# A change to a kernel

A Trainium2 kernel in Tile. Each change is traced through the code before it is run; then its result is given, and at the end why.

## The inputs

From the reference program:

~~~python
D_MODEL = 1024
BATCH = 1
SEQ = 256
DEPTH = 2
N_MEM = 256
D_MIX = D_MODEL
CONV_HEADS = 4
CONV_DIM = D_MIX // 4
CONV_WIDTH = 3
REC_HEADS = 4
REC_DIM = D_MIX // 2
REC_HEAD_DIM = REC_DIM // REC_HEADS
REC_EXPAND = 128
REC_FDIM = REC_HEADS * REC_EXPAND
CHUNK = 64
POOL_DIM = D_MIX - CONV_DIM - REC_DIM
POOL_WINDOWS = (2, 4, 8, 16)
POOL_GROUP = POOL_DIM // len(POOL_WINDOWS)
D_IN = 3 * CONV_DIM + 2 * REC_FDIM + 2 * REC_DIM + POOL_DIM
CA_HEADS = 4
CA_HEAD_DIM = D_MODEL // CA_HEADS
D_FF = 2816
ALPHA = (2.0 * DEPTH) ** 0.25
BETA = (8.0 * DEPTH) ** -0.25
LN_EPS = 1e-5
RMS_EPS = 1e-6
HEAD_DIM = 64
ROPE_THETA = 10000.0
EPS = 1e-6
Q_BLOCK = 128
A_HEADS = 4
MOBA_BLOCK = 256
MOBA_TOPK = 3
B_HEADS = 8
B_KV_HEADS = 2
WINDOW = 128
C_HEADS = 4
C_HALF = HEAD_DIM // 2
N_BRANCH = 3
CONV_W = 3
A_W = A_HEADS * HEAD_DIM
B_QW = B_HEADS * HEAD_DIM
B_KVW = B_KV_HEADS * HEAD_DIM
C_W = C_HEADS * HEAD_DIM
IN_COLS = sum(IN_SIZES)
_drawn_inputs = setup_inputs
def setup_inputs(seed=0):
    out = dict(first_inputs(seed))
    for name, value in second_inputs(seed + 1).items():
        if name != "x":
            out[name + "_2"] = value
    return out
def setup_inputs(seed=0):
    import zlib
    import numpy as np
    out = dict(_drawn_inputs(seed))
    spreads = {}
    factors = {'rec_norm_g': 8.0,
     'pool_scale': 8.0,
     'attn_norm_2': 2.759,
     'qn_a_2': 8.0,
     'kn_a_2': 8.0,
     'qn_b_2': 8.0,
     'kn_b_2': 8.0,
     'sinks_2': 5.985,
     'qn_c_2': 6.21,
     'kn_c_2': 5.924,
     'lam_k1_2': 6.246,
     'subln_2': 4.83,
     'mlp_norm_2': 3.692,
     'conv_b_2': 6.39}
    for name, (base, spread) in spreads.items():
        noise = np.random.default_rng([zlib.crc32(name.encode()), seed]).standard_normal(out[name].shape)
        drawn = base * np.exp(spread * noise) if base else spread * noise
        out[name] = __import__('jax').numpy.asarray(drawn.astype(out[name].dtype))
    for name, factor in factors.items():
        out[name] = (out[name] * factor).astype(out[name].dtype)
    return out
~~~

## The kernel

This version passes the check below. Parts that the changes do not touch are left out, as marked.

~~~python
from contextlib import ExitStack
import numpy as np
import concourse.bass as bass
import concourse.tile as tile
from concourse import mybir
from concourse.masks import make_identity
F32 = mybir.dt.float32
F32R = mybir.dt.float32r
U8 = mybir.dt.uint8
AF = mybir.ActivationFunctionType
OP = mybir.AluOpType
AX = mybir.AxisListType
PSUM = bass.MemoryType.PSUM
D = 1024
DEPTH = 2
DFF = 2816
NC_FF = DFF // 256
# ... lines 18 to 24 left out
def _slabs(w, kts=None):
    k, n = w.shape
    kts = list(range(k // 128)) if kts is None else list(kts)
    t = w.reshape(k // 128, 128, n // 512, 512)[kts]
    t = t.reshape(len(kts) // 2, 2, 128, n // 512, 512).transpose(3, 0, 2, 1, 4)
    return t.reshape(-1, 128, 1024)
# ... lines 31 to 39 left out
def _ffn_slabs(gate, up, down, depth):
    k = gate.shape[0]
    both = np.concatenate([gate.reshape(k, NC_FF, 1, 256), up.reshape(k, NC_FF, 1, 256)], axis=2)
    g = _slabs(both.reshape(k, NC_FF * 512)).reshape(NC_FF, 4, 128, 1024)
    d = down.reshape(NC_FF, 2, 128, 1024)
    return np.concatenate([(g if kind == "G" else d)[c] for kind, c in _ffn_order(depth)], axis=0)
def _qb_perm():
    cols = []
    for j in range(4):
        for h in (j, 4 + j):
            cols.extend(range(64 * h, 64 * h + 64))
    return np.array(cols)
# ... lines 52 to 54 left out
def _pack(i):
    f = np.float32
    a = {}
    w = []
    for l in range(DEPTH):
# ... lines 60 to 68 stand in the diff
    r = np.arange
    for l in range(DEPTH):
        wi = i["w_in_2"][l]
        comp = r(256).reshape(4, 2, 32).transpose(1, 0, 2).reshape(-1)
        head = np.concatenate([r(0, 512), r(512, 768), r(1280, 1536), qb, 1536 + comp, 1792 + comp])
        w.append(_slabs(wi[:, head]))
        w.append(_slabs256(wi[:, 2048:2304]))
        w.append(_slabs(wi[:, 2304:5376]))
        wp = np.concatenate([i["w_pb_2"][l][_qb_perm()], i["w_pa_2"][l], i["w_pc_2"][l]], axis=0)
        w.append(_slabs(wp))
        w.append(_slabs(i["w_out_2"][l]))
        w.append(_ffn_slabs(i["w_up_2"][l][:, :DFF], i["w_up_2"][l][:, DFF:], i["w_down_2"][l], MLP_DEPTH))
    a["w_stream"] = np.concatenate(w, axis=0)
    a["x"] = i["x"].reshape(2, 128, D)
    a["mem"] = i["mem"].reshape(2, 128, D)
    a["ln_gb"] = np.stack([i["ln_g"].reshape(DEPTH * 4, D), i["ln_b"].reshape(DEPTH * 4, D)], axis=1)
    def cols(v):
        return np.swapaxes(v.reshape(DEPTH, -1, 128), 1, 2)
    cw = i["conv_w"].reshape(DEPTH, 3, 2, 128).transpose(0, 3, 2, 1).reshape(DEPTH, 128, 6)
    a["cols1"] = np.concatenate([cw, cols(i["pool_scale"]), cols(i["rec_norm_g"])], axis=2)
    a["rec_lb"] = i["rec_lb"].reshape(DEPTH, 4, 128).transpose(2, 0, 1)
# ... lines 90 to 96 left out
    cv = np.concatenate([i["conv_w_2"], i["conv_b_2"][:, None, :]], axis=1)
    cv = cv.reshape(DEPTH, 4, 2, NC_FF, 2, 128).transpose(0, 5, 3, 2, 4, 1)
# ... lines 99 to 108 left out
    band = np.zeros((128, 4, 160), f)
# ... lines 110 to 138 left out
class Chain:
    def __init__(self, kern, gen):
        self.k, self.gen, self.ready, self.done = kern, gen, kern.t, False
    def step(self):
        k = self.k
        outer, k.mark = k.mark, k.t
        try:
            d = next(self.gen)
        except StopIteration:
            d, self.done = None, True
        if d is None or self.done:
# ... lines 150 to 154 left out
        else:
            self.ready = max(k.t, k.when[d.tensor.name])
# ... lines 157 to 160 left out
class Engine:
    def __init__(self, kern, key, eng):
        self.k, self.key, self.eng = kern, key, eng
    def __getattr__(self, name):
        fn = getattr(self.eng, name)
        def call(*args, **kw):
            r = fn(*args, **kw)
            self.k.issued(self.key, name, [a for a in list(args) + list(kw.values()) if hasattr(a, "tensor")],
                          kw.get("accum_out") is not None)
            return r
        return call
class Engines:
    def __init__(self, kern, nc):
        self.tensor = Engine(kern, "pe", nc.tensor)
        self.scalar = Engine(kern, "act", nc.scalar)
        self.vector = Engine(kern, "dve", nc.vector)
        self.gpsimd = Engine(kern, "pool", nc.gpsimd)
        self.sync = Engine(kern, "sp", nc.sync)
class Kernel:
# ... lines 180 to 185 stand in the diff
        self.tc, self.ins, self.out = tc, ins, out
        self.raw_nc = tc.nc
        self.nc = Engines(self, tc.nc)
        self.debug = debug
        self.nblocks = nblocks
        self.small = ctx.enter_context(tc.tile_pool(name="small", bufs=1))
        self.big = ctx.enter_context(tc.tile_pool(name="big", bufs=self.SLOTS))
        self.mid = ctx.enter_context(tc.tile_pool(name="mid", bufs=12))
        self.banks = ctx.enter_context(tc.tile_pool(name="banks", bufs=8, space=PSUM))
        ctx.enter_context(tc.manual_schedule())
        self.mark = 0.0
        self.free = dict.fromkeys(("pe", "act", "dve", "pool", "sp", "dma"), 0.0)
        self.when = {}
        self.read = {}
        self.by = {}
        self.psum = set()
# ... lines 202 to 205 left out
        self.nload = 0
        self.nprep = 0
        self.live = 0
        self.ring = 12
        self.nblk = 0
        self.used = 0
        self.half = ([], [])
# ... lines 213 to 218 stand in the diff
        return self.mid.tile([128, 512], dtype, tag="m", name=name)
    def tiny(self, shape, name, bufs=2, dtype=F32, tag=None):
        return self.small.tile(shape, dtype, tag=tag or name, name=name, bufs=bufs)
    def bank(self, name):
        t = self.banks.tile([128, 512], F32, tag="p", name=name)
        self.psum.add(t.tensor.name)
        return t
    @property
    def t(self):
        return self.free["pe"]
    @t.setter
    def t(self, v):
        self.free["pe"] = v
    def issued(self, key, name, aps, accum):
        names = [a.tensor.name for a in aps]
        start = self.free[key]
        if name == "dma_start":
            start = max(self.free["dma"], self.t, self.when.get(names[1], 0.0))
            size = 4e-6 * float(np.prod(aps[0].shape))
            self.free["dma"] = start + size / 0.33
            end = start + 2.0 + size / 0.33
            self.when[names[0]] = end
            return
        for n in names:
            if self.by.get(n) != key:
                start = max(start, self.when.get(n, 0.0))
        start = max(start, self.read.get(names[0], 0.0))
# ... lines 246 to 261 left out
        self.free[key] = end
        for n in names[1:]:
            self.read[n] = max(end, self.read.get(n, 0.0))
        end += self.LATENCY[key]
# ... lines 266 to 273 stand in the diff
            self.nload += 1
    def prep_one(self):
        nc = self.nc
        n = self.nprep
        self.load_more()
        hi, lo = self.b4("wh", F32R), self.b4("wl", F32R)
        raw = self.raw.pop(n)
        for e in ("act", "dve"):
            self.free[e] = max(self.free[e], self.t - 1.0)
        mark = self.mark
        nc.scalar.activation(hi, raw, AF.Copy)
        nc.vector.tensor_tensor(lo, raw, hi.bitcast(F32), OP.subtract)
        self.mark = mark
        self.blk[n] = (hi, lo)
        self.nprep += 1
        self.live += 1
        self.load_more()
    def prep_more(self):
        while self.nprep < self.nblocks and self.live < self.ring:
            spare = self.nprep - self.used
            if spare >= 5 and self.free["dve"] > self.t + 0.3:
                break
            self.prep_one()
    def take(self, k):
        b = list(range(self.nblk, self.nblk + k))
        self.nblk += k
        return b
    def spawn(self, gen):
        c = Chain(self, gen)
        self.chains.append(c)
        return c
# ... lines 305 to 316 left out
    def idle(self, until=None):
# ... lines 318 to 320 left out
        assert nxt, ("nothing left to wait for", self.pos, self.live, self.ring, self.nprep, self.nblocks)
# ... lines 322 to 352 left out
    def phase(self, a, b, free=False):
        assert len(a) == len(b)
        end = len(self.half[0]) + len(a)
        if free:
            end += 99
        self.ends.extend([end] * len(a))
        self.half[0].extend(a)
        self.half[1].extend(b)
# ... lines 361 to 407 left out
    def linear(self, xf, nchunk, blocks, done, deps=None):
        segs = []
        for c in range(nchunk):
            cell = {}
            def out(cell=cell):
                if "p" not in cell:
                    cell["p"] = self.bank("lin")
                return cell["p"]
            for s in range(2):
                units = [(blocks[4 * c + k // 2], 512 * (k % 2), 512, lambda k=k: xf(k), out, k == 0, k == 7)
                         for k in range(4 * s, 4 * s + 4)]
                post = (lambda c=c, cell=cell: done(c, cell.pop("p"))) if s else None
                segs.append(Seg(units, deps[s] if deps and c == 0 else None, post))
        return segs
    def transposes(self, src, n, k=None):
# ... lines 423 to 426 left out
    def split(self, xt, j0, ps, n):
        nc = self.nc
        xh = xt[:, 0, j0:j0 + n, :].rearrange("p a b -> p (a b)")
        xl = xt[:, 1, j0:j0 + n, :].rearrange("p a b -> p (a b)")
        nc.scalar.activation(xh, ps, AF.Copy)
        nc.vector.tensor_tensor(xl, ps, xh.bitcast(F32), OP.subtract)
    def split_scaled(self, xt, j0, ps, g, n):
# ... lines 434 to 437 left out
        xh = xt[:, 0, j0:j0 + n, :].rearrange("p a b -> p (a b)")
        xl = xt[:, 1, j0:j0 + n, :].rearrange("p a b -> p (a b)")
        nc.scalar.activation(xh, y, AF.Copy)
        nc.vector.tensor_tensor(xl, y, xh.bitcast(F32), OP.subtract)
    def new_xt(self, name):
        return [self.b4(name, F32R).rearrange("p (s k t) -> p s k t", s=2, k=4) for _ in range(2)]
    @staticmethod
    def xget(xt):
        return lambda k: (xt()[k // 4][:, 0, k % 4, :], xt()[k // 4][:, 1, k % 4, :])
    def rsqrt(self, v, n):
        self.nc.gpsimd.tensor_tensor(v, v, self.neghalf[:, :n], OP.pow)
    def to_xt(self, src, xt, q):
        tp = self.transposes(lambda j: src[:, 512 * q + 128 * j:512 * q + 128 * j + 128], 4)
# ... lines 451 to 461 stand in the diff
        nc.vector.memset(self.neghalf, -0.5)
        def const(key, shape, dtype=F32):
            t = sm.tile(shape, dtype, name=key)
# ... lines 465 to 502 stand in the diff
        nc.scalar.activation(t[:, 1:3], t[:, 1:3], AF.Exp)
        nc.vector.tensor_tensor(t[:, 3], t[:, 1], t[:, 2], OP.add)
        nc.vector.reciprocal(t[:, 3], t[:, 3])
        nc.vector.tensor_tensor(t[:, 1], t[:, 1], t[:, 3], OP.mult)
        nc.vector.tensor_tensor(t[:, 2], t[:, 2], t[:, 3], OP.mult)
        nc.vector.tensor_tensor(t[:, 4], t[:, 1], t[:, 2], OP.add)
        nc.vector.tensor_tensor(t[:, 4], t[:, 4], t[:, 1], OP.subtract)
        nc.vector.tensor_scalar(t[:, 5], t[:, 4], -1.0, 1.0, OP.mult, OP.add)
        self.lb, self.oml = t[:, 4], t[:, 5]
    def load_gb(self, idx):
# ... lines 513 to 519 stand in the diff
        nc = self.nc
        g, b = gb
        h = self.h[hf]
        r = self.b4("h")
        c = self.b4("lnc")
        v = self.tiny([128, 8], "lnv")
        s1, nm, sq, ve = v[:, 0:2], v[:, 2:3], v[:, 3:5], v[:, 5:6]
        sl = [slice(512 * j, 512 * j + 512) for j in range(2)]
        for j, s in enumerate(sl):
            nc.vector.scalar_tensor_tensor(r[:, s], h[:, s], ALPHA * scale, banks[j], OP.mult, OP.add,
                                           accum_out=s1[:, j:j + 1])
        nc.vector.tensor_scalar(nm, s1[:, 0:1], s1[:, 1:2], -1.0 / D, OP.add, OP.mult)
        for j, s in enumerate(sl):
            nc.scalar.activation(c[:, s], r[:, s], AF.Square, bias=nm, accum_out=sq[:, j:j + 1])
        for j, s in enumerate(sl):
            nc.vector.scalar_tensor_tensor(r[:, s], r[:, s], nm, g[:, s], OP.add, OP.mult)
        nc.vector.tensor_scalar(ve, sq[:, 0:1], sq[:, 1:2], 1.0 / D, OP.add, OP.mult)
        nc.vector.tensor_scalar(ve, ve, 1e-5 * scale * scale, None, OP.add)
# ... lines 538 to 546 left out
    def feed(self, hf, src, m, cols=None):
        nc = self.nc
        xt = self.xt[hf] = self.new_xt("x")
# ... lines 550 to 555 left out
        def rest():
            yield m[1]
            out(1)
            if cols is not None:
                rs = self.rs[hf] = self.tiny([128, 1], "rs", 4)
# ... lines 561 to 565 left out
        self.next[hf][1] = self.spawn(rest())
    def then(self, hf, gen):
        self.next[hf] = [None, None]
        self.next[hf][0] = self.spawn(gen)
# ... lines 570 to 580 left out
    def ffn_phase(self, hidden, finish, depth):
# ... lines 582 to 587 left out
        for hf in range(2):
# ... lines 589 to 596 left out
            for kind, c in order:
                bl = blocks[kind, c]
# ... lines 599 to 642 left out
    def ffn(self, idx, cols=None):
# ... lines 644 to 647 left out
    def mixer(self, l):
# ... lines 649 to 654 left out
            def f(c, ps):
                if c == 0:
                    zfq[hf] = self.b4("zfq")
                    nc.scalar.activation(zfq[hf][:, :512], ps, AF.Sigmoid)
                elif c == 1:
                    nc.scalar.activation(zfq[hf][:, 512:], ps, AF.Copy)
                    chains["s", hf] = self.spawn(self.scores(hf, l, zfq[hf]))
                elif c == 2:
                    vg[hf] = self.b4("vg")
                    nc.scalar.activation(vg[hf][:, :512], ps, AF.Copy)
                elif c == 3:
                    nc.scalar.activation(vg[hf][:, 512:], ps, AF.Sigmoid)
                    chains["r", hf] = self.spawn(self.recur(hf, l, chains, vg))
                elif c == 4:
                    zc[hf] = self.b4("zc")
                    nc.scalar.activation(zc[hf][:, :512], ps, AF.Copy)
                else:
                    nc.vector.tensor_tensor(zc[hf][:, 512:768], zc[hf][:, 256:512], ps[:, 0:256], OP.mult)
                    nc.scalar.activation(zc[hf][:, 768:1024], ps[:, 256:512], AF.Copy)
                    chains["c", hf] = self.spawn(self.conv_pool(hf, l, zc))
            return f
        bl = self.take(24)
# ... lines 677 to 681 left out
        bl = self.take(8)
        banks = [[], []]
        def done_out(hf):
            def f(c, ps):
                banks[hf].append(ps)
                if c == 1:
                    self.then(hf, self.layer_norm(hf, banks[hf], 1.0, gb))
# ... lines 689 to 701 left out
    def scores(self, hf, l, zfq):
# ... lines 703 to 729 left out
        ps = self.bank("lev")
        product(ps)
        nc.vector.tensor_tensor(qk[:, :512], qk[:, :512], ft[:, :512], OP.mult)
        at = At(self.mark)
# ... lines 734 to 736 left out
        while m <= 64:
# ... lines 738 to 759 left out
            else:
                for b in range(nb):
                    s0, t0 = 2 * m * b, 2 * m * b + m
# ... lines 763 to 773 left out
    def recur(self, hf, l, chains, vg):
        nc = self.nc
        yield from self.wait(chains, [("s", hf)])
# ... lines 777 to 779 left out
        ps = self.bank("o")
# ... lines 781 to 785 left out
        on = self.b4("on")
# ... lines 787 to 799 left out
    def conv_pool(self, hf, l, zcs):
# ... lines 801 to 807 left out
        src = [zc[:, 512:640], zc[:, 640:768], zc[:, 0:128], zc[:, 128:256]]
# ... lines 809 to 825 left out
        ps = self.bank("pool")
# ... lines 827 to 840 left out
        ps = self.bank("pool2")
# ... lines 842 to 847 left out
    def mem_kv(self, l):
        nc = self.nc
        mt = [None, None]
        tok = []
        for mh in range(2):
            mm = self.b4("mem")
            nc.gpsimd.dma_start(mm, self.ins["mem"][mh])
# ... lines 855 to 858 left out
        def mem_in(mh):
            mt[mh] = self.new_xt("memt")
            yield tok[mh]
            for q in range(2):
                self.to_xt(tok[mh], mt[mh], q)
        mc = [self.spawn(mem_in(mh)) for mh in range(2)]
        def k_chain(mh, c, kt):
            yield kt
            tp = self.transposes(lambda j: kt[:, 128 * j:128 * j + 128], 4)
            if self.kT[c] is None:
                self.kT[c] = self.b4("kT").rearrange("p (a s) -> p a s", a=4)
            nc.scalar.activation(self.kT[c][:, :, 128 * mh:128 * mh + 128],
                                 tp.rearrange("p (a s) -> p a s", a=4), AF.Copy)
        def done_k(mh):
            def f(c, ps):
                kt = self.b4("ktok")
# ... lines 875 to 892 stand in the diff
        self.ot = [None, None]
        ch = {}
        kch = self.kch
        def attend(hf, c, qt):
# ... lines 897 to 901 left out
            while not all(k in kch and kch[k].done and kch[k].ready <= self.t for k in ((0, c), (1, c))):
# ... lines 903 to 909 left out
            mx = self.tiny([128, 6], "camx")
            nc.vector.tensor_reduce(mx[:, 0:2], ps.rearrange("p (e s) -> p e s", e=2), axis=AX.X, op=OP.max)
            nc.vector.tensor_scalar(mx[:, 2:4], mx[:, 0:2], -1.0 / 16, None, OP.mult)
            p = self.b4("cap")
            for e in range(2):
                s = slice(256 * e, 256 * e + 256)
                nc.scalar.activation(p[:, s], ps[:, s], AF.Exp, bias=mx[:, 2 + e:3 + e], scale=1.0 / 16,
                                     accum_out=mx[:, 4 + e:5 + e])
            nc.vector.reciprocal(mx[:, 4:6], mx[:, 4:6])
            for e in range(2):
                s = slice(256 * e, 256 * e + 256)
                nc.vector.tensor_scalar(p[:, s], p[:, s], mx[:, 4 + e:5 + e], None, OP.mult)
            yield None
            tp = self.transposes(lambda j: p[:, 128 * j:128 * j + 128], 4)
# ... lines 924 to 929 stand in the diff
                    j = 2 * e + d
                    for s in range(2):
# ... lines 932 to 935 left out
            if self.ot[hf] is None:
                self.ot[hf] = self.new_xt("ot")
            self.split(self.ot[hf][c], 0, ps, 4)
        def done_q(hf):
            def f(c, ps):
                qt = self.b4("qt")
                nc.scalar.activation(qt[:, :512], ps, AF.Copy)
                ch[hf, c] = self.spawn(attend(hf, c, qt))
            return f
# ... lines 945 to 950 stand in the diff
        banks = [[], []]
        def done_o(hf):
            def f(c, ps):
                banks[hf].append(ps)
                if c == 1:
                    self.then(hf, self.layer_norm(hf, banks[hf], 1.0, gb))
            return f
        self.phase(*[self.linear(self.xget(lambda hf=hf: self.ot[hf]), 2, bl, done_o(hf),
                                 [lambda hf=hf, c=c: [ch.get((hf, c))] for c in range(2)]) for hf in range(2)])
        yield True
    def consts2(self):
        nc, ins = self.nc, self.ins
        self.amask = self.const("amask", [128, 256])
        self.rope = []
        for hf in range(2):
            t = self.tiny([128, 192], f"rope{hf}", 2, tag="sh4")
            nc.gpsimd.dma_start(t, ins["rope"][hf])
            self.rope.append(t)
        self.cols2 = []
        for l in range(DEPTH):
            t = self.small.tile([128, 17], F32, name=f"cols2{l}")
            nc.gpsimd.dma_start(t, ins["cols2"][l])
            self.cols2.append(t)
    def consts2_layer(self, l):
        nc, ins = self.nc, self.ins
# ... lines 976 to 978 left out
        src = ins["rows2"]
        nc.gpsimd.dma_start(rows, bass.AP(tensor=src.tensor, offset=src.offset + l * 776, ap=[[0, 128], [1, 776]]))
# ... lines 981 to 984 left out
        for hf in range(2):
# ... lines 986 to 994 left out
        self.sinks = rows[:, o:o + 8]
        lt = self.tiny([128, 2, 32], "lamt", bufs=1)
# ... lines 997 to 999 left out
        ls = self.tiny([128, 3], "lams", bufs=1)
        nc.vector.tensor_reduce(ls[:, 0:2], lt, axis=AX.X, op=OP.add)
        nc.scalar.activation(ls[:, 0:2], ls[:, 0:2], AF.Exp)
        nc.vector.tensor_tensor(ls[:, 2:3], ls[:, 1:2], ls[:, 0:1], OP.subtract)
        nc.vector.tensor_scalar(ls[:, 2:3], ls[:, 2:3], LAM_INIT[l], None, OP.subtract)
        self.neglam = ls[:, 2:3]
# ... lines 1006 to 1018 stand in the diff
        if cols is None:
            nc.sync.dma_start(self.out[128 * hf:128 * hf + 128, :], x)
            return
        yield from self.feed(hf, x, m, cols)
    def head_norm_rope(self, hf, ps, nh, w, tabs, out):
        nc = self.nc
        n = nh * w
        tmp = self.b4("rt")
        sq, t = tmp[:, :n], tmp[:, 512:512 + n]
        ss = self.tiny([128, 16], "hss")
        nc.scalar.activation(sq, ps, AF.Square, scale=self.rs[hf])
        nc.vector.tensor_reduce(ss[:, :nh], sq.rearrange("p (h d) -> p h d", h=nh), axis=AX.X, op=OP.add)
        nc.vector.tensor_scalar(ss[:, :nh], ss[:, :nh], 1.0 / w, 1e-6, OP.mult, OP.add)
        self.rsqrt(ss[:, :nh], nh)
        yield None
        nc.vector.tensor_scalar(ss[:, :nh], ss[:, :nh], self.rs[hf], None, OP.mult)
# ... lines 1035 to 1037 left out
        for (h0, h1, tb) in tabs:
# ... lines 1039 to 1044 left out
            nc.vector.tensor_tensor(sw[:, :, hw:], tt[:, :, :hw], sb[:, :, hw:], OP.mult)
            nc.vector.tensor_tensor(oo, oo, sw, OP.add)
    def mixer2(self, l):
# ... lines 1048 to 1053 stand in the diff
        def tab(kind, hf, qk):
            return self.tab[kind, hf][:, :, qk, :]
# ... lines 1056 to 1062 stand in the diff
            if tl not in self.qk2[hf]:
                self.qk2[hf][tl] = self.b4("qkT")
            dst = self.qk2[hf][tl][:, o0:o0 + n]
            nc.scalar.activation(dst, tp[:, :n], AF.Copy)
# ... lines 1067 to 1072 stand in the diff
                    self.v2[hf] = self.b4("v2")
                    nc.scalar.activation(self.v2[hf][:, 0:256], ps[:, 0:256], AF.Copy, scale=self.rs[hf])
                    nc.scalar.activation(self.v2[hf][:, 256:384], ps[:, 384:512], AF.Copy, scale=self.rs[hf])
                    ch["kb", hf] = self.spawn(qk_chain(hf, ps[:, 256:384], 2, 64, [(0, 2, tab("b", hf, 1))], "kb"))
                    ch["a", hf] = self.spawn(self.attn_a(hf, ch))
                elif c == 2:
                    ch["qb", hf] = self.spawn(qk_chain(hf, ps, 8, 64, [(0, 8, tab("b", hf, 0))], "qb"))
                    ch["b", hf] = self.spawn(self.attn_b(hf, ch))
                elif c == 3:
                    ch["qc", hf] = self.spawn(qk_chain(hf, ps, 16, 32, [(0, 8, tab("c", hf, 0)), (8, 16, tab("c", hf, 1))], "c"))
                elif c == 4:
                    nc.scalar.activation(self.v2[hf][:, 384:640], ps[:, 0:256], AF.Copy, scale=self.rs[hf])
                    ch["c", hf] = self.spawn(self.attn_c(hf, ch))
                else:
# ... lines 1087 to 1093 stand in the diff
        b3 = self.take(24)
        both = []
        for hf in range(2):
            xf = self.xget(lambda hf=hf: self.xt[hf])
            d = done(hf)
            segs = self.linear(xf, 4, b1, d, self.on_x(hf))
# ... lines 1100 to 1107 left out
            segs += self.linear(xf, 6, b3, lambda c, ps, d=d: d(c + 5, ps))
            both.append(segs)
        self.phase(*both)
        yield True
        wb = self.take(8)
        self.mg = [None, None]
        mch = {}
        self.mt2 = [None, None]
        def merge_chain(hf):
            yield self.mg[hf]
            self.mt2[hf] = self.new_xt("mt2")
            for q in range(2):
                self.to_xt(self.mg[hf], self.mt2[hf], q)
        both = []
        for hf in range(2):
            segs = []
            yf = self.xget(lambda hf=hf: self.yt[hf])
            for n in range(2):
                cell = {}
                def out(br, cell=cell):
                    if br not in cell:
                        cell[br] = self.bank("br")
                    return cell[br]
                def part(brs, n=n, hf=hf, cell=cell):
                    g = self.gate[hf]
                    s = slice(512 * n, 512 * n + 512)
                    if self.mg[hf] is None:
                        self.mg[hf] = self.b4("mg")
                    mg = self.mg[hf]
# ... lines 1137 to 1145 stand in the diff
                def deps(br, hf=hf):
                    return [ch.get((b, hf)) for b in br]
                def mk(k, br, k0, k1, n=n, yf=yf, out=out):
                    return (wb[4 * n + k // 2], 512 * (k % 2), 512, lambda k=k: yf(k),
                            lambda br=br: out(br), k == k0, k == k1)
                segs.append(Seg([mk(k, 1, 0, 3) for k in range(4)], lambda deps=deps: deps("b"), lambda part=part: part((1,))))
# ... lines 1152 to 1154 left out
        self.phase(*both)
        yield True
        bl = self.take(8)
        banks = [[], []]
        def done_out(hf):
# ... lines 1160 to 1166 stand in the diff
        yield True
    def new_yt(self, hf):
        if self.yt[hf] is None:
            self.yt[hf] = self.new_xt("yt")
        return self.yt[hf]
    def wait(self, ch, keys):
        while not all(k in ch and ch[k].done and ch[k].ready <= self.t for k in keys):
            yield 0.3
# ... lines 1175 to 1180 stand in the diff
                nc.tensor.matmul(ps[:, nk * i + 128 * kh:nk * i + 128 * kh + 128],
                                 q[r0:r0 + nr, qc:qc + 128], k[kh][r0:r0 + nr, kc:kc + 128],
                                 start=True, stop=True)
        n = len(heads)
        p3 = ps[:, :n * nk].rearrange("p (h s) -> p h s", h=n)
        own = p3[:, :, 128 * hf:128 * hf + 128]
        nc.vector.tensor_tensor(own, own, self.amask[:, 0:128][:, None, :].to_broadcast([128, n, 128]), OP.add)
        if window and hf:
            pv = p3[:, :, 0:128]
            nc.vector.tensor_tensor(pv, pv, self.amask[:, 128:256][:, None, :].to_broadcast([128, n, 128]), OP.add)
        return p3
    def pv(self, hf, p3, n, w, vcol):
        nc = self.nc
        nk = hf + 1
        tiles = [(i, kh) for i in range(n) for kh in range(nk)]
        pT = self.b4("pT")
        for g in range(0, len(tiles), 4):
            grp = tiles[g:g + 4]
            tp = self.transposes(lambda j: p3[:, grp[j][0], 128 * grp[j][1]:128 * grp[j][1] + 128], len(grp))
            nc.scalar.activation(pT[:, 128 * g:128 * (g + len(grp))], tp[:, :128 * len(grp)], AF.Copy)
        yield None
        ps = self.bank("pvo")
        for x, (i, kh) in enumerate(tiles):
            nc.tensor.matmul(ps[:, w * i:w * i + w], pT[:, 128 * x:128 * x + 128],
                             self.v2[kh][:, vcol(i):vcol(i) + w], start=(kh == 0), stop=(kh == nk - 1))
        self.po = ps
    def y_out(self, hf, on, kt0, n, g=None):
# ... lines 1208 to 1210 left out
        if g is None:
            self.split(yt[kt0 // 4], kt0 % 4, tp[:, 0:128 * n], n)
        else:
            self.split_scaled(yt[kt0 // 4], kt0 % 4, tp[:, 0:128 * n], g, n)
    def softmax_group(self, p3, n, nk, scale, sink=None, norm=True):
        nc = self.nc
        p = self.b4("pe")
        pv = p[:, :n * nk].rearrange("p (h s) -> p h s", h=n)
        mx = self.tiny([128, 24], "amx", bufs=4)
        m, nm, sm, sk = mx[:, 0:n], mx[:, 4:4 + n], mx[:, 8:8 + n], mx[:, 12:12 + n]
        nc.vector.tensor_reduce(m, p3, axis=AX.X, op=OP.max)
        if sink is None:
            nc.vector.tensor_scalar(nm, m, -scale, None, OP.mult)
        else:
            nc.vector.scalar_tensor_tensor(m, m, scale, sink, OP.mult, OP.max)
# ... lines 1226 to 1234 stand in the diff
        return pv, sm
    def head_out(self, on, po, slots, sm):
        n, st = len(slots), slots[1] - slots[0] if len(slots) > 1 else 1
        o = on.rearrange("p (h d) -> p h d", d=64)[:, slots[0]:slots[-1] + 1:st]
        self.nc.vector.tensor_tensor(o, po[:, :64 * n].rearrange("p (h d) -> p h d", h=n),
                                     sm[:, :, None].to_broadcast([128, n, 64]), OP.mult)
    def attn_a(self, hf, ch):
        yield from self.wait(ch, [("qa", 0), ("qa", hf)])
        nk = 128 * (hf + 1)
        q = self.qk2[hf][0]
# ... lines 1245 to 1252 stand in the diff
        yield from self.y_out(hf, on, 4, 2)
    def attn_b(self, hf, ch):
        yield from self.wait(ch, [("kb", 0), ("kb", hf), ("qb", hf)])
        nk = 128 * (hf + 1)
        q = self.qk2[hf][0][:, 512:]
        ks = [self.qk2[j][1][:, 512:640] for j in range(hf + 1)]
        on = self.k2("bon")
# ... lines 1260 to 1267 stand in the diff
        yield from self.y_out(hf, on, 0, 4)
    def attn_c(self, hf, ch):
        nc = self.nc
        yield from self.wait(ch, [("qc", 0), ("qc", hf)])
        nk = 128 * (hf + 1)
        q = self.qk2[hf][1]
# ... lines 1274 to 1281 stand in the diff
            yield None
            yield from self.pv(hf, pv, 1, 64, lambda i: 384 + 64 * h)
# ... lines 1284 to 1286 left out
        ss = self.tiny([128, 4], "css")
        nc.vector.tensor_tensor(sq, v, v, OP.mult)
        nc.vector.tensor_reduce(ss, sq, axis=AX.X, op=OP.add)
        nc.vector.tensor_scalar(ss, ss, 1.0 / 64, 1e-6, OP.mult, OP.add)
        self.rsqrt(ss, 4)
        nc.vector.tensor_tensor(v, v, ss[:, :, None].to_broadcast([128, 4, 64]), OP.mult)
        yield from self.y_out(hf, on, 6, 2, self.subg)
    def mlp(self, l, last):
        nc = self.nc
        edge = {}
        cv = self.conv2.rearrange("p (c j k) -> p c j k", c=NC_FF, j=4)
        def hidden(hf, ps, hts, c):
            u = self.b4("u")
            nc.scalar.activation(u[:, :512], ps, AF.Copy, scale=self.rs[hf])
            yield u
            while hf == 1 and c not in edge:
# ... lines 1303 to 1313 left out
            if hf == 0:
                e = self.tiny([128, 4, 2], "edge", bufs=6)
                nc.vector.tensor_copy(e, t4[:, :, 126:128])
                edge[c] = e
            else:
                e = edge.pop(c)
                x = self.tiny([128, 4, 3], "edgx", bufs=2)
                nc.vector.tensor_tensor(x[:, :, 0:2], e, w[:, :, 0:1].to_broadcast([128, 4, 2]), OP.mult)
                nc.vector.tensor_tensor(x[:, :, 2], e[:, :, 1], w[:, :, 1], OP.mult)
                nc.vector.tensor_tensor(y[:, :, 0:2], y[:, :, 0:2], x[:, :, 0:2], OP.add)
                nc.vector.tensor_tensor(y[:, :, 0], y[:, :, 0], x[:, :, 2], OP.add)
            yield None
            s = self.k2("ms")[:, 0:256].rearrange("p (j t) -> p j t", j=2)
            nc.scalar.activation(s, y[:, 0:2, :], AF.Silu)
# ... lines 1328 to 1332 left out
            hts.append(ht)
        def finish(hf, banks):
# ... lines 1335 to 1345 stand in the diff
    def program(self):
        for l in range(DEPTH):
            self.ring = 12
            yield from self.ffn(4 * l)
            self.ring = 11
            yield from self.mixer(l)
            yield from self.cross(l)
            self.ring = 12
            if l < DEPTH - 1:
                yield from self.ffn(4 * l + 3)
        self.consts2()
        self.consts2_layer(0)
        yield from self.ffn(4 * DEPTH - 1, self.cols2[0][:, 0:8])
        for l in range(DEPTH):
            self.ring = 9
            yield from self.mixer2(l)
            self.ring = 12
            yield from self.mlp(l, l == DEPTH - 1)
            if l + 1 < DEPTH:
                self.consts2_layer(l + 1)
def _body(tc, ins, out, nblocks, debug=None):
    with ExitStack() as ctx:
        Kernel(ctx, tc, ins, out, nblocks, debug).build()
def kernel(**inputs):
# ... lines 1370 to 1373 left out
    ins = {k: nc.dram_tensor(f"in_{k}_dram", a.shape, mybir.dt.from_np(a.dtype), kind="ExternalInput").ap()
# ... lines 1375 to 1380 left out
~~~

## The check

Each version is built for the chip and then run in the instruction-level simulator with its race detector on. The run must end, and the outputs must be finite and agree with the reference within bounds. A version can fail by a data race, a semaphore race, a deadlock, NaN or inf, wrong values, a read of memory that it has not written, or a refusal by the build. The simulator fills memory that was never written with NaN and refuses most reads of bytes that still belong to an earlier tile. Tile gives a tile its slot at its first write; tiles of one tag take their slots in the order in which the code first writes them, while other ready work may be reordered; a deadlock over slots is found when the kernel is built.

## Change 1, to the kernel above

~~~diff
--- before.py
+++ after.py
@@ -60,9 +60,11 @@
         w.append(_ffn_slabs(i["ffn1_gate"][l], i["ffn1_up"][l], i["ffn1_down"][l], FFN_DEPTH))
         w.append(_slabs(i["w_in"][l][:, _IN1_COLS]))
         w.append(_slabs(i["ca_k"][l]))
-        w.append(_slabs(i["ca_v"][l]))
+        cv = _slabs(i["ca_v"][l])
+        w.append(cv[:4])
         w.append(_slabs(i["w_out"][l], MIX_ORDER))
         w.append(_slabs(i["ca_q"][l]))
+        w.append(cv[4:])
         w.append(_slabs(i["ca_o"][l]))
         w.append(_ffn_slabs(i["ffn2_gate"][l], i["ffn2_up"][l], i["ffn2_down"][l], FFN_DEPTH))
     qb = 768 + _qb_perm()
@@ -180,6 +182,7 @@
     LAG = 3
     RAW = 4
     SLACK = 0.6
+    HOLDS = 3
     SLOTS = 42
     LATENCY = {"pe": 0.25, "act": 0.25, "dve": 0.2, "pool": 0.25}
     def __init__(self, ctx, tc, ins, out, nblocks, debug=None):
@@ -213,6 +216,7 @@
         self.pos = [0, 0]
         self.ends = []
         self.todo = None
+        self.holds = 0
     def b4(self, name, dtype=F32):
         return self.big.tile([128, 1024], dtype, tag="b", name=name)
     def k2(self, name, dtype=F32):
@@ -266,8 +270,8 @@
         self.when[names[0]] = max(end, self.when.get(names[0], 0.0))
         self.by[names[0]] = key
         self.mark = max(self.mark, end)
-    def load_more(self):
-        while self.nload < min(self.nblocks, self.nprep + self.RAW):
+    def load_more(self, most=None):
+        while self.nload < min(self.nblocks, most or self.nprep + self.RAW):
             n = self.nload
             self.raw[n] = self.b4("raw")
             self.nc.sync.dma_start(self.raw[n], self.ins["w_stream"][n])
@@ -451,11 +455,11 @@
         self.split(xt[q], 0, tp, 4)
     def setup(self):
         nc, ins, sm = self.nc, self.ins, self.small
-        self.h = [None, None]
+        self.h = [self.b4("h") for _ in range(2)]
         self.xt = [None, None]
-        for hf in range(2):
-            self.h[hf] = self.b4("h")
-            nc.scalar.dma_start(self.h[hf], ins["x"][hf])
+        nc.sync.dma_start(self.h[0], ins["x"][0])
+        self.load_more(2)
+        nc.sync.dma_start(self.h[1], ins["x"][1])
         self.ident = sm.tile([128, 128], F32, name="ident")
         make_identity(nc, self.ident)
         self.neghalf = sm.tile([128, 16], F32, name="neghalf")
@@ -465,38 +469,41 @@
             nc.gpsimd.dma_start(t, ins[key])
             return t
         self.const = const
-        def x_in(hf):
-            yield self.h[hf]
-            self.xt[hf] = self.new_xt("x")
-            for q in range(2):
-                self.to_xt(self.h[hf], self.xt[hf], q)
         self.next = {}
         self.rs = [None, None]
         for hf in range(2):
-            c = self.spawn(x_in(hf))
-            self.next[hf] = [c, c]
+            self.xt[hf] = self.new_xt("x")
+            self.t = max(self.t, self.when[self.h[hf].tensor.name])
+            cs = []
+            for q in range(2):
+                self.to_xt(self.h[hf], self.xt[hf], q)
+                cs.append(self.spawn(iter(())))
+                self.prep_one()
+            self.next[hf] = cs
     def consts1(self):
         ins = self.ins
+        yield 20.0
         lv = self.b4("lv")
-        self.nc.gpsimd.dma_start(lv[:, :768], ins["levels"])
-        self.levels = self.tiny([128, 768], "levels", 1, U8, tag="sh5")
-        self.nc.vector.tensor_copy(self.levels, lv[:, :768])
+        self.nc.sync.dma_start(lv[:, :768], ins["levels"])
         band = self.tiny([128, 640], "band", 1, tag="sh1")
-        self.nc.gpsimd.dma_start(band, ins["band"])
+        self.nc.sync.dma_start(band, ins["band"])
         self.band = band.rearrange("p (g t) -> p g t", g=4)
         self.cols1 = []
         self.wpool = []
         for l in range(DEPTH):
             c = self.small.tile([128, 12], F32, name=f"cols1{l}")
-            self.nc.gpsimd.dma_start(c, ins["cols1"][l])
+            self.nc.sync.dma_start(c, ins["cols1"][l])
             self.cols1.append(c)
         rl = self.small.tile([128, DEPTH, 4], F32, name="reclb")
-        self.nc.gpsimd.dma_start(rl, ins["rec_lb"])
-        self.rl = rl
-    def lower_bound(self):
+        self.nc.sync.dma_start(rl, ins["rec_lb"])
+        yield rl
+        self.levels = self.tiny([128, 768], "levels", 1, U8, tag="sh5")
+        self.nc.vector.tensor_copy(self.levels, lv[:, :768])
+        self.lower_bound(rl)
+    def lower_bound(self, rl):
         nc = self.nc
         t = self.small.tile([128, 6, 4], F32, name="lbt")
-        a0, a1 = self.rl[:, 0, :], self.rl[:, 1, :]
+        a0, a1 = rl[:, 0, :], rl[:, 1, :]
         nc.vector.tensor_tensor(t[:, 0], a0, a1, OP.max)
         nc.vector.tensor_tensor(t[:, 1], a0, t[:, 0], OP.subtract)
         nc.vector.tensor_tensor(t[:, 2], a1, t[:, 0], OP.subtract)
@@ -513,7 +520,7 @@
         g, b = self.b4("lng"), self.b4("lnb")
         src = self.ins["ln_gb"]
         for t, j in ((g, 0), (b, 1)):
-            self.nc.gpsimd.dma_start(t, bass.AP(tensor=src.tensor, offset=src.offset + (2 * idx + j) * D,
+            self.nc.sync.dma_start(t, bass.AP(tensor=src.tensor, offset=src.offset + (2 * idx + j) * D,
                                                 ap=[[0, 128], [1, D]]))
         return g, b
     def layer_norm(self, hf, banks, scale, gb, cols=None):
@@ -875,18 +882,23 @@
                 nc.scalar.activation(kt[:, :512], ps, AF.Copy)
                 kch[mh, c] = self.spawn(k_chain(mh, c, kt))
             return f
-        def done_v(mh):
-            def f(c, ps):
+        def done_v(mh, c):
+            def f(_, ps):
                 if c == 0:
                     self.v[mh] = self.b4("v")
                 nc.scalar.activation(self.v[mh][:, 512 * c:512 * c + 512], ps, AF.Copy)
+                self.vch.add((mh, c))
             return f
         bl = self.take(8)
         self.phase(*[self.linear(self.xget(lambda mh=mh: mt[mh]), 2, bl, done_k(mh),
                                  [lambda mh=mh: [mc[mh]]] * 2) for mh in range(2)])
         yield True
-        bl = self.take(8)
-        self.phase(*[self.linear(self.xget(lambda mh=mh: mt[mh]), 2, bl, done_v(mh)) for mh in range(2)])
+        self.vch = set()
+        def more_v(c):
+            bl = self.take(4)
+            self.phase(*[self.linear(self.xget(lambda mh=mh: mt[mh]), 1, bl, done_v(mh, c)) for mh in range(2)])
+        self.more_v = more_v
+        more_v(0)
         yield True
     def cross(self, l):
         nc = self.nc
@@ -924,6 +936,8 @@
             pT = p[:, 512:]
             nc.scalar.activation(pT, tp, AF.Copy)
             yield None
+            while not {(0, c), (1, c)} <= self.vch:
+                yield 0.3
             ps = self.bank("po")
             for e in range(2):
                 for d in range(2):
@@ -945,6 +959,8 @@
         bl = self.take(8)
         self.phase(*[self.linear(self.xget(lambda hf=hf: self.xt[hf]), 2, bl, done_q(hf),
                                  self.on_x(hf)) for hf in range(2)])
+        yield True
+        self.more_v(1)
         yield True
         gb = self.load_gb(4 * l + 2)
         bl = self.take(8)
@@ -1006,13 +1022,16 @@
         sg = self.tiny([128, 1], "sublng", bufs=1)
         nc.vector.tensor_scalar(sg, self.cols2[l][:, 16:17], 1.0 - LAM_INIT[l], None, OP.mult)
         self.subg = sg
-    def residual(self, hf, banks, cols):
+    def residual(self, hf, banks, cols, scale=None):
         nc = self.nc
         x = self.h[hf]
         m = []
         for j in range(2):
             s = slice(512 * j, 512 * j + 512)
-            nc.vector.tensor_tensor(x[:, s], x[:, s], banks[j], OP.add)
+            if scale is None:
+                nc.vector.tensor_tensor(x[:, s], x[:, s], banks[j], OP.add)
+            else:
+                nc.vector.scalar_tensor_tensor(x[:, s], banks[j], scale, x[:, s], OP.mult, OP.add)
             m.append(At(self.mark))
         if self.debug is not None:
             self.debug(self, hf, x)
@@ -1048,6 +1067,7 @@
         nc = self.nc
         self.qk2 = [{}, {}]
         self.v2 = [None, None]
+        self.hrs = [None, None]
         self.gate = [[None] * 3 for _ in range(2)]
         self.yt = [None, None]
         ch = {}
@@ -1056,7 +1076,9 @@
         def qk_chain(hf, ps, nh, w, tabs, key, kb=False):
             o = self.b4("qkr")
             n = nh * w
+            self.holds += 1
             yield from self.head_norm_rope(hf, ps, nh, w, tabs, o[:, :n])
+            self.holds -= 1
             yield None
             tp = self.transposes(lambda j: o[:, 128 * j:128 * j + 128], n // 128)
             tl, o0 = {"a": (0, 0), "qb": (0, 512), "c": (1, 0), "kb": (1, 512)}[key]
@@ -1067,6 +1089,9 @@
             self.qk2[hf][key] = dst
         def done(hf):
             def f(c, ps):
+                if c == 5:
+                    self.hrs[hf] = self.tiny([128, 1], "hrs", 4)
+                    nc.vector.tensor_scalar(self.hrs[hf], self.rs[hf], 0.5, None, OP.mult)
                 if c == 0:
                     ch["qa", hf] = self.spawn(qk_chain(hf, ps, 8, 64, [(0, 4, tab("a", hf, 0)), (4, 8, tab("a", hf, 1))], "a"))
                 elif c == 1:
@@ -1087,7 +1112,7 @@
                     g, half = divmod(c - 5, 2)
                     if half == 0:
                         self.gate[hf][g] = self.b4("gate")
-                    nc.scalar.activation(self.gate[hf][g][:, 512 * half:512 * half + 512], ps, AF.Sigmoid, scale=self.rs[hf])
+                    nc.scalar.activation(self.gate[hf][g][:, 512 * half:512 * half + 512], ps, AF.Tanh, scale=self.hrs[hf])
             return f
         b1 = self.take(16)
         b2 = self.take(2)
@@ -1137,9 +1162,9 @@
                     for br in brs:
                         ps = cell.pop(br)
                         if br == 1:
-                            nc.vector.tensor_tensor(mg[:, s], ps, g[1][:, s], OP.mult)
+                            nc.vector.scalar_tensor_tensor(mg[:, s], g[1][:, s], 1.0, ps, OP.add, OP.mult)
                         else:
-                            nc.vector.tensor_tensor(g[br][:, s], ps, g[br][:, s], OP.mult)
+                            nc.vector.scalar_tensor_tensor(g[br][:, s], g[br][:, s], 1.0, ps, OP.add, OP.mult)
                             nc.vector.tensor_tensor(mg[:, s], mg[:, s], g[br][:, s], OP.add)
                     if 2 in brs and n == 1:
                         mch[hf] = self.spawn(merge_chain(hf))
@@ -1160,7 +1185,7 @@
             def f(c, ps):
                 banks[hf].append(ps)
                 if c == 1:
-                    self.then(hf, self.residual(hf, banks[hf], self.cols2[l][:, 8:16]))
+                    self.then(hf, self.residual(hf, banks[hf], self.cols2[l][:, 8:16], 0.5))
             return f
         self.phase(*[self.linear(self.xget(lambda hf=hf: self.mt2[hf]), 2, bl, done_out(hf),
                                  [lambda hf=hf: [mch.get(hf)]] * 2) for hf in range(2)])
@@ -1175,6 +1200,9 @@
     def group_scores(self, hf, heads, q, k, window):
         nc = self.nc
         nk = 128 * (hf + 1)
+        while self.holds >= self.HOLDS:
+            yield 0.3
+        self.holds += 1
         ps = self.bank("as")
         for i, (r0, nr, qc, kc) in enumerate(heads):
             for kh in range(hf + 1):
@@ -1226,9 +1254,12 @@
             nc.vector.tensor_scalar(nm, m, -1.0, None, OP.mult)
             nc.vector.tensor_tensor(sk, sink, m, OP.subtract)
             nc.scalar.activation(sk, sk, AF.Exp)
+        yield None
         for i in range(n):
             nc.scalar.activation(pv[:, i, :], p3[:, i, :], AF.Exp, bias=nm[:, i:i + 1], scale=scale,
                                  accum_out=sm[:, i:i + 1])
+        self.holds -= 1
+        yield None
         if sink is not None:
             nc.vector.tensor_tensor(sm, sm, sk, OP.add)
         nc.vector.reciprocal(sm, sm)
@@ -1245,8 +1276,8 @@
         ks = [self.qk2[j][0] for j in range(hf + 1)]
         on = self.k2("aon")[:, 0:256]
         for b in range(2):
-            p3 = self.group_scores(hf, [(64 * b, 64, 128 * t, 256 + 128 * t) for t in range(2)], q, ks, False)
-            pv, sm = self.softmax_group(p3, 2, nk, 0.125)
+            p3 = yield from self.group_scores(hf, [(64 * b, 64, 128 * t, 256 + 128 * t) for t in range(2)], q, ks, False)
+            pv, sm = yield from self.softmax_group(p3, 2, nk, 0.125)
             yield None
             yield from self.pv(hf, pv, 2, 64, lambda i: 64 * (2 * i + b))
             self.head_out(on, self.po, [b, 2 + b], sm)
@@ -1260,8 +1291,8 @@
         n = 4 if hf == 0 else 2
         for t0 in range(0, 4, n):
             for b in range(2):
-                p3 = self.group_scores(hf, [(64 * b, 64, 128 * t, 0) for t in range(t0, t0 + n)], q, ks, True)
-                pv, sm = self.softmax_group(p3, n, nk, 0.125, self.sinks[:, 4 * b + t0:4 * b + t0 + n])
+                p3 = yield from self.group_scores(hf, [(64 * b, 64, 128 * t, 0) for t in range(t0, t0 + n)], q, ks, True)
+                pv, sm = yield from self.softmax_group(p3, n, nk, 0.125, self.sinks[:, 4 * b + t0:4 * b + t0 + n])
                 yield None
                 yield from self.pv(hf, pv, n, 64, lambda i: 256 + 64 * b)
                 self.head_out(on, self.po, [2 * t + b for t in range(t0, t0 + n)], sm)
@@ -1274,8 +1305,8 @@
         ks = [self.qk2[j][1] for j in range(hf + 1)]
         on = self.k2("con")[:, 0:256]
         for h in range(4):
-            p3 = self.group_scores(hf, [(32 * h, 32, 128 * t, 256 + 128 * t) for t in range(2)], q, ks, False)
-            pv, sm = self.softmax_group(p3, 2, nk, 32 ** -0.5)
+            p3 = yield from self.group_scores(hf, [(32 * h, 32, 128 * t, 256 + 128 * t) for t in range(2)], q, ks, False)
+            pv, sm = yield from self.softmax_group(p3, 2, nk, 32 ** -0.5)
             nc.vector.tensor_scalar(sm[:, 1:2], sm[:, 1:2], self.neglam, None, OP.mult)
             nc.vector.tensor_scalar(pv[:, 0, :], pv[:, 0, :], sm[:, 0:1], None, OP.mult)
             nc.vector.scalar_tensor_tensor(pv[:, 0, :], pv[:, 1, :], sm[:, 1:2], pv[:, 0, :], OP.mult, OP.add)
@@ -1335,11 +1366,8 @@
             self.then(hf, self.residual(hf, banks, None if last else self.cols2[l + 1][:, 0:8]))
         yield from self.ffn_phase(hidden, finish, MLP_DEPTH)
     def build(self):
-        self.load_more()
         self.setup()
-        self.prep_more()
-        self.consts1()
-        self.lower_bound()
+        self.spawn(self.consts1())
         self.main(self.program())
         for hf in range(2):
             self.finish(self.next[hf][0])
~~~

### Trace

1. The hunks in order.
   - `_pack`: `ca_v` slabs split 4/4 in `w_stream`.
   - Class constants and init: `HOLDS = 3`, `self.holds`.
   - `load_more(most)`: a cap on the preload.
   - `setup`: x loads on sync, direct transposes, four `prep_one` calls, empty chains.
   - `consts1`: now a generator on the sync queue; `lower_bound(rl)`.
   - `load_gb`: moves to sync.
   - `mem_kv`/`cross`: V produced in two phases, `self.vch`, `more_v`.
   - `residual`: optional scale.
   - `mixer2`: Tanh gates, `hrs`, hold counting in `qk_chain`.
   - `group_scores`/`softmax_group`: now generators with yields; six callers use `yield from`.
   - `build`: initial `load_more` and `prep_more` removed.

2. Does the stream order match the takes? `_slabs` of a 1024×1024 weight transposes to (n//512, pair, 128, 2, 512), giving 8 slabs: 0..3 for column chunk 0, 4..7 for chunk 1. So `cv[:4]` is V chunk 0 and `cv[4:]` chunk 1. The takes run k 8, `more_v(0)` 4, `w_out` 8, q 8, `more_v(1)` 4, o 8. The pack has `ca_k`, `cv[:4]`, `w_out`, `ca_q`, `cv[4:]`, `ca_o`. They agree, and the total is unchanged.

3. V writes. `linear(..., 1, bl, done_v(mh, c))` calls `done(0, ps)`; `f(_, ps)` ignores the 0 and uses the outer c. For c=0, `self.v[mh]` is created and columns 0..511 written; for c=1, columns 512..1023 of the same tile. Could an `attend` read columns not yet written? The added `while not {(0, c), (1, c)} <= self.vch: yield 0.3` precedes the `po` matmuls, and the set is filled only after the ACT copy is issued. Tile then sees read after write. `self.vch = set()` is renewed in each `mem_kv`, before that layer's `cross`.

4. Can that wait hang? `cross` queues q, yields True, calls `more_v(1)`, yields True, and only then queues the o phase, whose deps name the attends. The V chunk 1 phase has no deps on attends. No cycle is formed among generators.

5. `setup`. Both h tiles are named, but slots go at first write: h[0], raw0, raw1, h[1], in sync-queue order. `most or self.nprep + self.RAW` with most=2 loads blocks 0 and 1. The first `prep_one` calls `load_more()` with nprep=0, bringing loads to 4, so `self.raw.pop(0)` exists. Four trips consume blocks 0..3 and issue loads up to block 7. `self.when[self.h[hf].tensor.name]` is set by `issued` for `dma_start`. `to_xt` needs `ident`, which `make_identity` writes earlier.

6. Does `spawn(iter(()))` behave? `next` raises StopIteration, so `self.done = True` and d is None. The modelled ready time may be early, but real ordering of `xt` comes from Tile's tracking. Later preparation depends on the main loop, whose lines are left out.

7. `consts1`. `yield 20.0` uses the numeric form, as `yield 0.3` does. `yield rl` takes the tile branch, and `when` holds rl from its DMA. `levels` is written by `tensor_copy` from `lv`; `band` and `cols1` are DMA loads. Their readers are in the mixer, after an entire FFN of 11 chunks of gate, up and down. That span is far beyond 20 units in the modelled time. `lower_bound(rl)` writes every t column before reading it.

8. The sync queue now carries gb and constants beside raw loads. These are plain copies, legal on that queue. Does the shared queue add a cycle? Tag `b` tiles take slots in code order in any case, and the sync order is that same code order.

9. Gate algebra. `hrs` = rs/2 is written at c=5, before the first Tanh uses it; chunks 5..10 come from `d(c + 5)`. Sigmoid(x) = 0.5(1+tanh(x/2)). Branch 1 gives `mg = (g+1)*ps`; branches 0 and 2 give `(g+1)*ps` and add. So `mg` is doubled, and `residual(..., 0.5)` computes `banks*0.5 + x`. The MLP call leaves scale None, correctly. Each new `scalar_tensor_tensor` has one PSUM tensor input, which the Trainium skill's PSUM page allows for VectorE.

10. Hold counts. `qk_chain` raises the count without waiting and lowers it after `head_norm_rope`, which has only a plain yield. Attention raises it in `group_scores` and lowers it after the exps, again across `yield None` only. No holder waits on another hold, so `holds >= 3` always clears. All six call sites changed to `yield from`, so p3 and (pv, sm) are values, not generators.

11. Are PSUM score banks overcommitted? The `as` bank lives from scores to the exps, now across one more yield. Admission at 3 holds leaves room among 8 banks for linear, transpose and output banks, though qk holders admit themselves freely.

12. `mx` has `bufs=4`. Do more than four live at once? In a and b, `sm` lives until `head_out`; in c it is last used in the pv scaling. Before, c's mx crossed no yield, so chains a0, a1, b0, b1 gave at most 4. Now c's crosses two yields, so six chains could hold six. A fifth write waiting on DVE ahead of the last uses of all four held tiles would deadlock. Timing counts against it: a is spawned at chunk 1 with two trips, b at chunk 2, c only after chunk 4, so a is likely finished when c begins, leaving b0, b1, c0, c1 = 4. The printed lines do not prove this.

13. Big slots. `mt` (4 tiles) now lives until `more_v(1)`, across the mixer output and q phases. Around `w_out`: h 2, weights up to 22, raw 4, mt 4, kT 2, v 2, mixed input 4, gb 2 = 42 of `SLOTS = 42`. Layer norm needs r and c for half 0 after that half's mixed input (2 tiles) can retire. This is tight. `spare >= 5` with a busy DVE can hold fewer blocks, and the left-out scheduling decides the exact peak. It is a possible, not a shown, deadlock.

14. Weighing. Data flow, stream order, algebra and operand legality close. The riskiest new access is `attend` c=1 reading V chunk 1, closed by the `self.vch` loop. What remains is slot deadlock through `amx` or tag `b`, neither forced by the printed lines. The forecast is a pass, with a deadlock found at the build as the main alternative.

Verdict before the run: it passes the check (chance of passing: 66 in 100).

### Result

The version deadlocked.

~~~text
DeadlockException: Deadlock detected!
Tile amx_10800 (needed by I-10801, InstTensorReduce from kernel.py::169) is waiting for a slot of tag 'amx' (without tag= or offset=, a tile's tag is its name) of pool 'small' (bufs=4); all of that tag's slots are held by amx_10511, amx_10553, amx_10647, amx_10683.
If the tiles on a line above must be live at the same time, raise bufs= for their tag or give some of them another tag.
  line 1405, in kernel: with tile.TileContext(nc) as tc:
~~~

## Trying a fix

Step 12 found it: `amx_10800`, written by the `InstTensorReduce` of `softmax_group`, is the fifth tile against `bufs=4`. Six attention chains may each hold one across the added yields, so six slots are needed; only 16 of the tile's 24 columns are used.

~~~diff
--- before.py
+++ after.py
@@ -1245,5 +1245,5 @@
         p = self.b4("pe")
         pv = p[:, :n * nk].rearrange("p (h s) -> p h s", h=n)
-        mx = self.tiny([128, 24], "amx", bufs=4)
+        mx = self.tiny([128, 16], "amx", bufs=6)
         m, nm, sm, sk = mx[:, 0:n], mx[:, 4:4 + n], mx[:, 8:8 + n], mx[:, 12:12 + n]
         nc.vector.tensor_reduce(m, p3, axis=AX.X, op=OP.max)
~~~

Each chain finishes with its tile before its next trip, so three branches by two halves hold at most six. With `n` at most 4, the last slice ends at column 16. Six tiles of 64 bytes per partition equal four of 96, so the SBUF total stays at 384 bytes. What weighs against a pass is a later deadlock over tag `b`, `m` or the PSUM banks that this one hid. Chance of passing: 77 in 100.

The patched version passed the check.

The run bears the cause out: six `amx` slots of 16 columns end the shortage, and no second fault shows; it does not prove six the smallest count, and the patched version was not run on a chip. The patch cures the fault and gives up no overlap and no part of the change, only the eight spare columns of `mx`. No hunk was tested alone.

## Why change 1 failed

The rule comes from the check: a tile takes its slot at its first write, in the order of the code, so a write that finds every slot of its tag held by tiles whose last uses can only come after it never gets one. Here the `tensor_reduce` that opens a tile and the printed last uses of the open ones are all VectorE instructions. Before the change, c opened and finished its tile in one step, so only a and b held one across a yield. A c tile could still make five, so only the order the build took protected these lines. The message does not name the chains that hold the four tiles, so it is not shown whether a c tile held across the new yields was among them. The left-out lines 1284 to 1286 of `attn_c` are taken not to use `sm`.

On a chip. The build stops while the instructions are being ordered, so no program exists and nothing reaches a chip.

On a chip. The build stops while the instructions are being ordered, so no program exists and nothing reaches a chip.

The trace in hindsight. Step 12 found the shortage, then set it aside with "a is likely finished when c begins". That timing was assumed. Its count for the version before, "gave at most 4", was also one short: a c step opens its own tile while a0, a1, b0 and b1 may each hold one. No printed line makes c wait for a to finish with its tile: `attn_c` waits at its start only for `("qc", 0), ("qc", hf)`, and `attn_a` may itself be delayed by `while self.holds >= self.HOLDS`, by two new yields per trip, and by two trips.

Step 10 rightly closed the hold counter against hanging on itself, but did not ask how long `mx` outlives the hold. Comparing `self.holds -= 1` with the later `nc.vector.reciprocal(sm, sm)` and `head_out` shows that the counter guards score banks, not `amx`.

Step 14 then called neither slot risk forced and forecast a pass, although no printed line bounded the tiles by four. Step 13's fear for tag `b` did not come true: the patched version keeps the V lines and `SLOTS = 42`, and it passed.

To carry over. When a change adds yields between a tile's first write and its last use, recount how many chains can hold that tag at once against its `bufs`. Accept fewer slots only where the code itself bounds the open tiles, by a wait, a counter or an order, or where an open tile can finish without the waiting write, not on an estimate of which chain finishes first.
